# Final combine stage: five of the eight token tiles have their weighted expert rows summed on TensorE in PSUM, with a full-depth row buffer

A Trainium2 kernel in raw Bass, reviewed for correctness before it was run.

## The reference

~~~python
import math
import jax
import jax.numpy as jnp
from jax import lax
import numpy as np
D_MODEL = 1024
BATCH = 1
SEQ = 1024
DEPTH = 2
N_HEADS_A = 8
HEAD_DIM_A = 64
ROPE_DIM_A = HEAD_DIM_A // 4
DILATED_BRANCHES = ((128, 1), (512, 4), (2048, 16))
MLA_HEADS = 8
MLA_NOPE = 64
MLA_ROPE = 32
MLA_V = 64
MLA_Q_RANK = 256
MLA_KV_RANK = 128
ROPE_THETA = 500000.0
Q_BLOCK = 128
MIX_A = N_HEADS_A * HEAD_DIM_A
MIX_B = MLA_HEADS * MLA_V
ATTN_IN = 3 * MIX_A + MLA_Q_RANK + MLA_KV_RANK + MLA_ROPE
D_INNER = 2 * D_MODEL
SSD_HEADDIM = 64
SSD_HEADS = D_INNER // SSD_HEADDIM
SSD_GROUPS = 4
D_STATE = 128
D_CONV = 4
CHUNK = 256
XBC_DIM = D_INNER + 2 * SSD_GROUPS * D_STATE
SSD_IN = D_INNER + XBC_DIM + SSD_HEADS
N_GROUPS = 4
EXPERTS_PER_GROUP = 8
N_EXPERTS = N_GROUPS * EXPERTS_PER_GROUP
TOP_K_IN_GROUP = 2
D_EXPERT = 512
MOE_BLOCK = 128
NORM_EPS = 1e-6
kernel_name = 'hybrid_dilated_mla_ssd_hmoe'
def rmsnorm(x, g):
    xf = x.astype(jnp.float32)
    y = xf * lax.rsqrt(jnp.mean(xf * xf, axis=-1, keepdims=True) + NORM_EPS)
    return (y * g.astype(jnp.float32)).astype(x.dtype)
def rope_tables(positions, rot_dim):
    inv_freq = ROPE_THETA ** (-jnp.arange(0, rot_dim, 2, dtype=jnp.float32) / rot_dim)
    ang = positions.astype(jnp.float32)[..., None] * inv_freq
    return jnp.cos(ang), jnp.sin(ang)
def apply_rope(x, cos, sin):
    half = x.shape[-1] // 2
    c = cos[:, :, None, :].astype(x.dtype)
    s = sin[:, :, None, :].astype(x.dtype)
    x1, x2 = x[..., :half], x[..., half:]
    return jnp.concatenate([x1 * c - x2 * s, x2 * c + x1 * s], axis=-1)
def partial_rope(x, cos, sin):
    return jnp.concatenate([apply_rope(x[..., :ROPE_DIM_A], cos, sin), x[..., ROPE_DIM_A:]], axis=-1)
def dilated_branch(q, k, v, window, dilation):
    Bsz, S, H, Dh = q.shape
    span = window // dilation
    unit = span * dilation
    Sp = -(-S // unit) * unit
    nb = Sp // unit
    def residue_blocks(t):
        t = jnp.pad(t, ((0, 0), (0, Sp - S), (0, 0), (0, 0)))
        return t.reshape(Bsz, nb, span, dilation, H, Dh)
    def with_prev(t):
        prev = jnp.pad(t, ((0, 0), (1, 0), (0, 0), (0, 0), (0, 0), (0, 0)))[:, :-1]
        return jnp.concatenate([prev, t], axis=2)
    qs = residue_blocks(q)
    ks = with_prev(residue_blocks(k))
    vs = with_prev(residue_blocks(v))
    s = jnp.einsum('bnqrhd,bnkrhd->bnrhqk', qs, ks).astype(jnp.float32) * (Dh ** -0.5)
    qi = jnp.arange(span)[:, None]
    ki = jnp.arange(2 * span)[None, :]
    dist = qi + span - ki
    band = (dist >= 0) & (dist <= span)
    has_prev = (jnp.arange(nb)[:, None, None] > 0) | (ki[None] >= span)
    valid = band[None] & has_prev
    s = jnp.where(valid[None, :, None, None], s, -jnp.inf)
    m = jnp.max(s, axis=-1, keepdims=True)
    p = jnp.exp(s - m)
    l = jnp.sum(p, axis=-1)
    o = jnp.einsum('bnrhqk,bnkrhd->bnqrhd', p.astype(v.dtype), vs).astype(jnp.float32)
    l_q = jnp.moveaxis(l, -1, 2)
    o = o / l_q[..., None]
    lse = jnp.moveaxis(m[..., 0], -1, 2) + jnp.log(l_q)
    return o.reshape(Bsz, Sp, H, Dh)[:, :S], lse.reshape(Bsz, Sp, H)[:, :S]
def dilated_mixture_attention(q, k, v):
    outs, lses = [], []
    for window, dilation in DILATED_BRANCHES:
        o, lse = dilated_branch(q, k, v, window, dilation)
        outs.append(o)
        lses.append(lse)
    alpha = jax.nn.softmax(jnp.stack(lses), axis=0)
    return jnp.sum(alpha[..., None] * jnp.stack(outs), axis=0).astype(q.dtype)
def causal_block_attention(q, k, v):
    Bsz, S, H, Dk = q.shape
    nq = S // Q_BLOCK
    scale = Dk ** -0.5
    q_blocks = q.reshape(Bsz, nq, Q_BLOCK, H, Dk).swapaxes(0, 1)
    k_pos = jnp.arange(S)
    def one_block(args):
        qb, start = args
        s = jnp.einsum('bqhd,bkhd->bhqk', qb, k).astype(jnp.float32) * scale
        q_pos = start + jnp.arange(Q_BLOCK)
        s = jnp.where(k_pos[None, :] <= q_pos[:, None], s, -jnp.inf)
        p = jax.nn.softmax(s, axis=-1).astype(v.dtype)
        return jnp.einsum('bhqk,bkhd->bqhd', p, v)
    out = lax.map(one_block, (q_blocks, jnp.arange(nq) * Q_BLOCK))
    return out.swapaxes(0, 1).reshape(Bsz, S, H, v.shape[-1])
def hybrid_attention_mixer(h, rope_a, rope_b, w_in, q_norm, w_uq, kv_norm, w_ukv, w_out):
    Bsz, S, _ = h.shape
    proj = h @ w_in
    cuts = [MIX_A, 2 * MIX_A, 3 * MIX_A, 3 * MIX_A + MLA_Q_RANK, 3 * MIX_A + MLA_Q_RANK + MLA_KV_RANK]
    qa, ka, va, cq, ckv, kr = jnp.split(proj, cuts, axis=-1)
    qa = partial_rope(qa.reshape(Bsz, S, N_HEADS_A, HEAD_DIM_A), *rope_a)
    ka = partial_rope(ka.reshape(Bsz, S, N_HEADS_A, HEAD_DIM_A), *rope_a)
    va = va.reshape(Bsz, S, N_HEADS_A, HEAD_DIM_A)
    o_a = dilated_mixture_attention(qa, ka, va).reshape(Bsz, S, MIX_A)
    q = (rmsnorm(cq, q_norm) @ w_uq).reshape(Bsz, S, MLA_HEADS, MLA_NOPE + MLA_ROPE)
    q = jnp.concatenate([q[..., :MLA_NOPE], apply_rope(q[..., MLA_NOPE:], *rope_b)], axis=-1)
    kv = (rmsnorm(ckv, kv_norm) @ w_ukv).reshape(Bsz, S, MLA_HEADS, MLA_NOPE + MLA_V)
    k_rope = apply_rope(kr.reshape(Bsz, S, 1, MLA_ROPE), *rope_b)
    k = jnp.concatenate([kv[..., :MLA_NOPE], jnp.broadcast_to(k_rope, (Bsz, S, MLA_HEADS, MLA_ROPE))], axis=-1)
    v = kv[..., MLA_NOPE:]
    o_b = causal_block_attention(q, k, v).reshape(Bsz, S, MIX_B)
    return jnp.concatenate([o_a, o_b], axis=-1) @ w_out
def causal_depthwise_conv(u, w, b):
    width, ch = w.shape
    y = lax.conv_general_dilated(u, w[:, None, :], window_strides=(1,), padding=[(width - 1, 0)],
                                 dimension_numbers=('NWC', 'WIO', 'NWC'), feature_group_count=ch)
    return y + b
def ssd_chunked_scan(xs, dt, a, bm, cm):
    Bsz, S, H, P = xs.shape
    G, N = bm.shape[2], bm.shape[3]
    hg = H // G
    Sp = -(-S // CHUNK) * CHUNK
    nc = Sp // CHUNK
    def chunks(t):
        t = jnp.pad(t, [(0, 0), (0, Sp - S)] + [(0, 0)] * (t.ndim - 2))
        return t.reshape((Bsz, nc, CHUNK) + t.shape[2:]).swapaxes(0, 1)
    xc = chunks(xs.astype(jnp.float32).reshape(Bsz, S, G, hg, P))
    dtc = chunks(dt.reshape(Bsz, S, G, hg))
    bc = chunks(bm.astype(jnp.float32))
    cc = chunks(cm.astype(jnp.float32))
    a_g = a.reshape(G, hg)
    causal = jnp.tril(jnp.ones((CHUNK, CHUNK), dtype=bool))
    def step(state, inp):
        x, dtq, bq, cq = inp
        cs = jnp.cumsum(dtq * a_g, axis=1)
        seg = cs[:, :, None] - cs[:, None, :]
        decay = jnp.exp(jnp.where(causal[None, :, :, None, None], seg, -jnp.inf))
        xdt = x * dtq[..., None]
        cb = jnp.einsum('bign,bjgn->bijg', cq, bq)
        y = jnp.einsum('bijgh,bjghp->bighp', cb[..., None] * decay, xdt)
        y = y + jnp.einsum('bign,bghpn->bighp', cq, state) * jnp.exp(cs)[..., None]
        to_end = jnp.exp(cs[:, -1:] - cs)
        state = state * jnp.exp(cs[:, -1])[..., None, None] + jnp.einsum('bjgn,bjghp->bghpn', bq, to_end[..., None] * xdt)
        return state, y
    state0 = jnp.zeros((Bsz, G, hg, P, N), jnp.float32)
    _, ys = lax.scan(step, state0, (xc, dtc, bc, cc))
    return ys.swapaxes(0, 1).reshape(Bsz, Sp, H, P)[:, :S]
def ssd_mixer(h, w_in, conv_w, conv_b, dt_bias, a_log, d_skip, gate_norm, w_out):
    Bsz, S, _ = h.shape
    z, xbc, dt = jnp.split(h @ w_in, [D_INNER, D_INNER + XBC_DIM], axis=-1)
    xbc = jax.nn.silu(causal_depthwise_conv(xbc, conv_w, conv_b))
    xs, bm, cm = jnp.split(xbc, [D_INNER, D_INNER + SSD_GROUPS * D_STATE], axis=-1)
    xs = xs.reshape(Bsz, S, SSD_HEADS, SSD_HEADDIM)
    bm = bm.reshape(Bsz, S, SSD_GROUPS, D_STATE)
    cm = cm.reshape(Bsz, S, SSD_GROUPS, D_STATE)
    dt = jax.nn.softplus(dt.astype(jnp.float32) + dt_bias.astype(jnp.float32))
    a = -jnp.exp(a_log.astype(jnp.float32))
    y = ssd_chunked_scan(xs, dt, a, bm, cm) + d_skip.astype(jnp.float32)[:, None] * xs.astype(jnp.float32)
    y = y.reshape(Bsz, S, D_INNER) * jax.nn.silu(z.astype(jnp.float32))
    y = rmsnorm(y.reshape(Bsz, S, SSD_GROUPS, D_INNER // SSD_GROUPS), gate_norm.reshape(SSD_GROUPS, -1))
    return y.reshape(Bsz, S, D_INNER).astype(h.dtype) @ w_out
def hierarchical_moe(h, w_group, b_group, w_router, b_router, w_gate, w_up, w_down):
    Bsz, S, D = h.shape
    T = Bsz * S
    t = h.reshape(T, D)
    g_prob = jax.nn.softmax((t @ w_group).astype(jnp.float32) + b_group.astype(jnp.float32), axis=-1)
    g_val, g_idx = lax.top_k(g_prob, 1)
    e_logits = ((t @ w_router).astype(jnp.float32) + b_router.astype(jnp.float32)).reshape(T, N_GROUPS, EXPERTS_PER_GROUP)
    in_group = e_logits[jnp.arange(T), g_idx[:, 0]]
    e_val, e_idx = lax.top_k(in_group, TOP_K_IN_GROUP)
    gates = jax.nn.softmax(e_val, axis=-1) * g_val
    experts = g_idx * EXPERTS_PER_GROUP + e_idx
    tk = T * TOP_K_IN_GROUP
    flat_e = experts.reshape(tk)
    flat_g = gates.reshape(tk)
    flat_tok = jnp.repeat(jnp.arange(T, dtype=jnp.int32), TOP_K_IN_GROUP)
    order = jnp.argsort(flat_e)
    se, stok, sg = flat_e[order], flat_tok[order], flat_g[order]
    counts = jnp.bincount(flat_e, length=N_EXPERTS)
    starts = jnp.cumsum(counts) - counts
    padded = (counts + MOE_BLOCK - 1) // MOE_BLOCK * MOE_BLOCK
    pad_ends = jnp.cumsum(padded)
    pad_starts = pad_ends - padded
    dest = pad_starts[se] + jnp.arange(tk) - starts[se]
    n_blocks = -(-tk // MOE_BLOCK) + N_EXPERTS
    rows = n_blocks * MOE_BLOCK
    row_tok = jnp.zeros((rows,), jnp.int32).at[dest].set(stok)
    row_gate = jnp.zeros((rows,), jnp.float32).at[dest].set(sg)
    block_expert = jnp.minimum(jnp.searchsorted(pad_ends, jnp.arange(n_blocks) * MOE_BLOCK, side='right'), N_EXPERTS - 1)
    def expert_block(args):
        toks, gts, e = args
        xb = t[toks]
        hid = jax.nn.silu(xb @ w_gate[e]) * (xb @ w_up[e])
        return (hid @ w_down[e]) * gts[:, None].astype(xb.dtype)
    y_rows = lax.map(expert_block, (row_tok.reshape(n_blocks, MOE_BLOCK), row_gate.reshape(n_blocks, MOE_BLOCK), block_expert))
    y = jnp.zeros((T, D), h.dtype).at[row_tok].add(y_rows.reshape(rows, D).astype(h.dtype))
    return y.reshape(Bsz, S, D)
def setup_inputs(seed: int = 0) -> dict:
    key = jax.random.key(seed)
    ks = iter(jax.random.split(key, 32))
    f32 = jnp.float32
    n_even = (DEPTH + 1) // 2
    n_odd = DEPTH // 2
    def normal(shape, scale):
        return jax.random.normal(next(ks), shape, f32) * scale
    def gain(shape):
        return 1.0 + normal(shape, 0.02)
    x = normal((BATCH, SEQ, D_MODEL), 1.0)
    start = jax.random.randint(next(ks), (BATCH, 1), 0, 4096, dtype=jnp.int32)
    positions = start + jnp.arange(SEQ, dtype=jnp.int32)[None, :]
    attn_norm = gain((n_even, D_MODEL))
    w_in_attn = normal((n_even, D_MODEL, ATTN_IN), D_MODEL ** -0.5)
    mla_q_norm = gain((n_even, MLA_Q_RANK))
    w_uq = normal((n_even, MLA_Q_RANK, MLA_HEADS * (MLA_NOPE + MLA_ROPE)), MLA_Q_RANK ** -0.5)
    mla_kv_norm = gain((n_even, MLA_KV_RANK))
    w_ukv = normal((n_even, MLA_KV_RANK, MLA_HEADS * (MLA_NOPE + MLA_V)), MLA_KV_RANK ** -0.5)
    w_out_attn = normal((n_even, MIX_A + MIX_B, D_MODEL), (MIX_A + MIX_B) ** -0.5)
    ssd_norm = gain((n_odd, D_MODEL))
    w_in_ssd = normal((n_odd, D_MODEL, SSD_IN), D_MODEL ** -0.5)
    conv_w = normal((n_odd, D_CONV, XBC_DIM), D_CONV ** -0.5)
    conv_b = normal((n_odd, XBC_DIM), 0.02)
    dt0 = jnp.exp(jax.random.uniform(next(ks), (n_odd, SSD_HEADS), f32, math.log(1e-3), math.log(1e-1)))
    dt_bias = dt0 + jnp.log(-jnp.expm1(-dt0))
    a_log = jnp.log(jax.random.uniform(next(ks), (n_odd, SSD_HEADS), f32, 1.0, 16.0))
    d_skip = gain((n_odd, SSD_HEADS))
    gate_norm = gain((n_odd, D_INNER))
    w_out_ssd = normal((n_odd, D_INNER, D_MODEL), D_INNER ** -0.5)
    moe_norm = gain((DEPTH, D_MODEL))
    w_group = normal((DEPTH, D_MODEL, N_GROUPS), D_MODEL ** -0.5)
    b_group = normal((DEPTH, N_GROUPS), 0.01)
    w_router = normal((DEPTH, D_MODEL, N_EXPERTS), D_MODEL ** -0.5)
    b_router = normal((DEPTH, N_EXPERTS), 0.01)
    w_gate = normal((DEPTH, N_EXPERTS, D_MODEL, D_EXPERT), D_MODEL ** -0.5)
    w_up = normal((DEPTH, N_EXPERTS, D_MODEL, D_EXPERT), D_MODEL ** -0.5)
    w_down = normal((DEPTH, N_EXPERTS, D_EXPERT, D_MODEL), D_EXPERT ** -0.5)
    final_norm = gain((D_MODEL,))
    return {'x': x, 'positions': positions, 'attn_norm': attn_norm, 'w_in_attn': w_in_attn,
            'mla_q_norm': mla_q_norm, 'w_uq': w_uq, 'mla_kv_norm': mla_kv_norm, 'w_ukv': w_ukv,
            'w_out_attn': w_out_attn, 'ssd_norm': ssd_norm, 'w_in_ssd': w_in_ssd, 'conv_w': conv_w,
            'conv_b': conv_b, 'dt_bias': dt_bias, 'a_log': a_log, 'd_skip': d_skip,
            'gate_norm': gate_norm, 'w_out_ssd': w_out_ssd, 'moe_norm': moe_norm,
            'w_group': w_group, 'b_group': b_group, 'w_router': w_router, 'b_router': b_router,
            'w_gate': w_gate, 'w_up': w_up, 'w_down': w_down, 'final_norm': final_norm}
def reference(x, positions, attn_norm, w_in_attn, mla_q_norm, w_uq, mla_kv_norm, w_ukv, w_out_attn,
              ssd_norm, w_in_ssd, conv_w, conv_b, dt_bias, a_log, d_skip, gate_norm, w_out_ssd,
              moe_norm, w_group, b_group, w_router, b_router, w_gate, w_up, w_down, final_norm):
    rope_a = rope_tables(positions, ROPE_DIM_A)
    rope_b = rope_tables(positions, MLA_ROPE)
    for layer in range(DEPTH):
        i = layer // 2
        if layer % 2 == 0:
            x = x + hybrid_attention_mixer(rmsnorm(x, attn_norm[i]), rope_a, rope_b, w_in_attn[i],
                                           mla_q_norm[i], w_uq[i], mla_kv_norm[i], w_ukv[i], w_out_attn[i])
        else:
            x = x + ssd_mixer(rmsnorm(x, ssd_norm[i]), w_in_ssd[i], conv_w[i], conv_b[i], dt_bias[i],
                              a_log[i], d_skip[i], gate_norm[i], w_out_ssd[i])
        x = x + hierarchical_moe(rmsnorm(x, moe_norm[layer]), w_group[layer], b_group[layer],
                                 w_router[layer], b_router[layer], w_gate[layer], w_up[layer], w_down[layer])
    return rmsnorm(x, final_norm)
_drawn_inputs = setup_inputs
def setup_inputs(seed=0):
    import zlib
    import numpy as np
    out = dict(_drawn_inputs(seed))
    spreads = {}
    factors = {'attn_norm': 2.995,
     'mla_q_norm': 7.372,
     'd_skip': 160.935,
     'final_norm': 21.901,
     'mla_kv_norm': 3.864,
     'ssd_norm': 3.633,
     'conv_b': 4.314,
     'gate_norm': 5.209,
     'moe_norm': 2.783,
     'b_group': 7.535,
     'b_router': 5.154}
    for name, (base, spread) in spreads.items():
        noise = np.random.default_rng([zlib.crc32(name.encode()), seed]).standard_normal(out[name].shape)
        drawn = base * np.exp(spread * noise) if base else spread * noise
        out[name] = jnp.asarray(drawn.astype(out[name].dtype))
    for name, factor in factors.items():
        out[name] = (out[name] * factor).astype(out[name].dtype)
    return out
~~~

## The kernel before

This version passed the check below.

Parts that the change does not touch are left out, as marked.

~~~python
import math
from contextlib import ExitStack
import numpy as np
import concourse.bass as bass
from concourse import mybir
F32 = mybir.dt.float32
I32 = mybir.dt.int32
F32R = mybir.dt.float32r
ALU = mybir.AluOpType
ACT = mybir.ActivationFunctionType
AX = mybir.AxisListType
P = 128
D = 1024
S = 1024
NT = S // P
ND = D // P
HALF = 512
EPS = 1e-6
NEG = -1e30
HA, DH, ROPE_A = 8, 64, 16
HB, NOPE, ROPE_B, DV = 8, 64, 32, 64
KB = NOPE + ROPE_B
QR, KVR = 256, 128
MIX_A = HA * DH
ATTN_IN = 3 * MIX_A + QR + KVR + ROPE_B
THETA = 500000.0
BRANCHES = ((128, 1), (512, 4), (2048, 16))
DI, HS, G, N, HD = 2048, 32, 4, 128, 64
HG = HS // G
XBC = DI + 2 * G * N
SSD_IN = DI + XBC + HS
CONV = 4
NG, EPG, NE, DE = 4, 8, 32, 512
NL = NG + NE
NBLK = NE + 2 * S // P
MAGIC = 1.5 * 2.0 ** 23
NO_ROW = 8192
PIECE = D * DE // P // 2
RAW_SLOTS, SPLIT_SLOTS = 6, 4
KIND_OF = ('gate', 'gate', 'up', 'up') * 2 + ('down',) * 4
BLOCK_OF = (0,) * 4 + (1,) * 4 + (0, 0, 1, 1)
V_ATTN, V_MOE, V_SSD = 0, ND, 3 * ND
V_QN = 4 * ND
V_KVN = V_QN + QR // P
V_GATE = V_KVN + 1
V_BR = V_GATE + DI // P
V_DTB = V_BR + 2 * NL
V_ALOG = V_DTB + HS
V_DSKIP = V_ALOG + HS
NV = V_DSKIP + HS
NFREQ = ROPE_A + ROPE_B
C_ID = 0
C_FREQ = C_ID + P
C_EARLY = C_FREQ + NFREQ
C_MASKA = C_EARLY
C_MASKB = C_MASKA + S
C_UPPER = C_MASKB + S
C_STRICT = C_UPPER + P
C_ONES = C_STRICT + P
C_IOTA = C_ONES + P
C_TOK = C_IOTA + P
C_DESC = C_TOK + 2 * NT
C_GDESC = C_DESC + EPG
C_BLK = C_GDESC + NG
NC_ = C_BLK + (NBLK - NE)
# ... lines 66 to 86 left out
PRIMED = 4
class Stage:
# ... lines 89 to 93 left out
    def sb(self, name, shape, dt=F32):
        return self.ctx.enter_context(self.nc.sbuf_tensor(f"{self.name}_{name}", shape, dt))
    def ps(self, name, shape, dt=F32):
        return self.ctx.enter_context(self.nc.psum_tensor(f"{self.name}_{name}", shape, dt))
    def sem(self, name):
        s = self.nc.alloc_semaphore(f"{self.name}_{name}")
# ... lines 100 to 114 left out
def split_product(nc, out, left, right, start, stop):
# ... lines 116 to 118 left out
    return nc.tensor.matmul(out, ll, rh, start=False, stop=stop)
def keep_busy(nc, K, out, n):
    for _ in range(n):
        nc.tensor.transpose(out, K.ident, K.ident)
# ... lines 123 to 129 left out
LOW = QR + KVR + ROPE_B
BLOCKS = ((0, MIX_A), (MIX_A, MIX_A), (3 * MIX_A, LOW), (2 * MIX_A, MIX_A))
Q_BLK, K_BLK, L_BLK, V_BLK = range(4)
def project_stage(nc, K, A, F):
    UNITS = [(b, t) for b in range(len(BLOCKS)) for t in range(NT)]
    NU, NQK = len(UNITS), 2 * NT
    NW = ND * len(BLOCKS)
    RAW, RING, TOK, BANKS = 6, 9, 3, 3
    with Stage(nc, "proj") as st:
        HH, HL = (st.sb(n, [P, ND, S], F32R) for n in ("x_high", "x_low"))
# ... lines 140 to 176 left out
        PIECES = NW + len(later)
# ... lines 178 to 196 left out
        def _(sp):
# ... lines 198 to 205 left out
            def store(i):
                b, t = divmod(i, NT)
                sp.wait_ge(kept, i + 1)
                dst = (K.QA, K.KA)[b].rearrange("(i a) r n -> (a r) i n", a=2)
                sp.dma_start(dst[:, :, tile(t)], cols[i % 2][:, :, :]).then_inc(stored[i % 2], 16)
            sp.dma_start(K.consts[:, 0:C_EARLY], A["consts"][:, 0:C_EARLY]).then_inc(consts_in, 16)
            x_tile(0)
# ... lines 213 to 240 left out
        def _(pe):
# ... lines 242 to 279 left out
            for u, (b, t) in enumerate(UNITS):
                multiply(u)
                if u == 0:
                    pe.wait_ge(pos_cast, 1)
                    nc.tensor.transpose(pp[:, 0, 0:NT], posf[:, :], K.ident[0:NT, 0:NT]).then_inc(pos_turned, 1)
                    pe.wait_ge(vecs_in, 16)
                    nc.tensor.transpose(pp[0:2 * ND, 1, :], K.vecs[:, V_MOE:V_MOE + 2 * ND], K.ident).then_inc(gains_turned, 1)
                if 0 <= u - 2 < NQK:
                    turn(u - 2)
        @block.scalar
        def _(act):
            def split_high(n):
                _, g, high, _ = piece(n)
                act.wait_ge(raw_loaded[n % RAW], 16 * (n // RAW + 1))
                if RING <= n < NW:
# ... lines 295 to 297 left out
                    else:
                        act.wait_ge(done, (b + 1) * NT)
                nc.scalar.activation(high, raw_of(n), ACT.Copy, scale=K.vecs[:, g:g + 1]).then_inc(w_high, 1)
            def take_root(t):
                act.wait_ge(mean, t + 1)
# ... lines 303 to 307 left out
            def evict(u):
# ... lines 309 to 321 left out
                else:
                    act.wait_ge(squares, NT)
                    act.wait_ge(x_turned, 2 * NT)
                    out = K.X[:, t, 0:MIX_A]
                nc.scalar.activation(out, pm[u % BANKS][:, 0:w], ACT.Copy, scale=rstd[:, t:t + 1]).then_inc(evicted, 1)
            act.wait_ge(one, 1)
            nc.scalar.activation(spare[:, :], spare[:, :], ACT.Sqrt)
# ... lines 329 to 353 left out
        def _(dve):
            V = nc.vector
# ... lines 356 to 409 left out
            def keep(i):
# ... lines 411 to 413 left out
                if i < NT:
                    V.tensor_scalar(cols[i % 2][:, :, :], pt[i % 2][:, :, :], -DH ** -0.5, None, ALU.mult).then_inc(kept, 1)
                else:
                    V.tensor_copy(cols[i % 2][:, :, :], pt[i % 2][:, :, :]).then_inc(kept, 1)
            def square_low(t):
                dve.wait_ge(evicted, L_BLK * NT + t + 1)
# ... lines 420 to 473 left out
def mla_stage(nc, K, A, F):
    with Stage(nc, "mla") as st:
# ... lines 476 to 560 left out
        def _(act):
# ... lines 562 to 569 left out
            for t in range(NT + 1):
                if t + 1 < NT:
                    high(t + 1)
                if t < NT:
# ... lines 574 to 576 left out
                    nc.scalar.activation(q[t % 2][:, :, :].rearrange("p h n -> p (h n)"), pq[:, 0:HB * KB], ACT.Copy,
                                         scale=-KB ** -0.5).then_inc(q_kept, 1)
                    act.wait_ge(kv_done, t + 1)
                    nc.scalar.activation(K.X[:, t, MIX_A:], pkv[:, 1, :], ACT.Copy).then_inc(v_kept, 1)
# ... lines 581 to 586 left out
        def _(dve):
            V = nc.vector
# ... lines 589 to 617 left out
def attention_stage(nc, K, early_dma):
    PAIRS = (HA + HB) // 2
    STEPS = [(p, t) for p in range(PAIRS) for t in range(NT)]
    NS, RING, BANKS, EARLY = len(STEPS), 4, 2, HALF // P
    with Stage(nc, "att") as st:
# ... lines 623 to 671 left out
        def _(pe):
# ... lines 673 to 695 left out
            def turn(s, a):
                n, t = 2 * s + a, STEPS[s][1]
                pe.wait_ge(exped, n + 1)
                for half in range(1 + (t >= 4)):
# ... lines 700 to 707 left out
                    for j in range(first, min(t + 1, first + 4)):
                        last = nc.tensor.transpose(tp[u % BANKS][:, j - first, :], pr[n % RING][:, j * P:(j + 1) * P], K.ident)
                    last.then_inc(t_hi if half else t_lo, 1)
            def weigh(s):
                p, t = STEPS[s]
# ... lines 713 to 722 left out
                for a in range(2):
                    r = (2 * s + a) % RING
                    last = nc.tensor.matmul(ov[s % 2][a * DH:(a + 1) * DH, 1, :], rden[:, r:r + 1].to_broadcast([P, DH]), K.ident,
                                            start=True, stop=True)
                last.then_inc(summed, 1)
            for s in range(NS + 2):
                if s < NS:
# ... lines 730 to 737 left out
        def _(dve):
# ... lines 739 to 749 left out
            def keep_low(s, a):
                n, c = 2 * s + a, min(STEPS[s][1] + 1, 4)
                dve.wait_ge(t_lo, n + 1)
                if s >= 2:
                    dve.wait_ge(summed, s - 1)
                nc.vector.tensor_copy(pT[s % 2][a][:, 0:c, :], tp[place[(n, 0)] % BANKS][:, 0:c, :]).then_inc(lo_kept, 1)
            def invert(s):
                dve.wait_ge(exped, 2 * s + 2)
                if s >= 2:
                    dve.wait_ge(summed, s - 1)
                r = 2 * s % RING
                nc.vector.reciprocal(rden[:, r:r + 2], den[:, r:r + 2]).then_inc(recip, 1)
# ... lines 762 to 778 left out
        def _(act):
# ... lines 780 to 787 left out
            def keep_high(s, a):
# ... lines 789 to 792 left out
                if s >= 2:
                    act.wait_ge(summed, s - 1)
                nc.scalar.activation(pT[s % 2][a][:, 4:t + 1, :], tp[place[(n, 1)] % BANKS][:, 0:t - 3, :], ACT.Copy).then_inc(hi_kept, 1)
            def keep_spread(s):
                act.wait_ge(summed, s + 1)
                if s >= 2:
                    act.wait_ge(out_ok, s - 1)
# ... lines 800 to 811 left out
def out_stage(nc, K, A):
    with Stage(nc, "out") as st:
# ... lines 814 to 826 left out
        def _(sp):
            for t in range(NT):
                if t >= 2:
                    sp.wait_ge(added, t - 1)
                sp.dma_start(x[t % 2][:, :], A["x"][t * P:(t + 1) * P, :]).then_inc(x_loaded[t % 2], 16)
            sp.dma_start(K.gain[:, :], K.G[0].partition_broadcast(P)).then_inc(gain_in, 16)
            sp.wait_ge(gain_in, 16)
        @block.tensor
        def _(pe):
            for t in range(NT):
                pe.wait_ge(o_low, t + 1)
                if t >= 2:
                    pe.wait_ge(added, t - 1)
                for k in range(ND):
                    if t == 0:
# ... lines 842 to 848 left out
        def _(act):
# ... lines 850 to 853 left out
            def square(t):
                act.wait_ge(added, t + 1)
                if t:
                    act.wait_ge(squares, t)
# ... lines 858 to 870 left out
        def _(dve):
# ... lines 872 to 876 left out
            V = nc.vector
# ... lines 878 to 882 left out
            for t in range(NT):
                dve.wait_ge(done, t + 1)
                dve.wait_ge(x_loaded[t % 2], 16 * (t // 2 + 1))
                nc.vector.tensor_tensor(K.X[:, t, :], x[t % 2][:, :], py[t % 2][:, :], ALU.add).then_inc(added, 1)
                if t + 2 < NT:
                    low(t + 2)
# ... lines 889 to 899 left out
def attention_layer(nc, K, A):
    with Stage(nc, "attn_layer") as outer:
        ctx, K.wo_loaded = outer.ctx, outer.sem("wo_loaded")
        def sb(name, shape):
            return ctx.enter_context(nc.sbuf_tensor(name, shape, F32))
# ... lines 905 to 907 left out
        with ExitStack() as early:
            def tmp(name, shape, dt=F32):
                return early.enter_context(nc.sbuf_tensor(name, shape, dt))
            F = Names()
# ... lines 912 to 922 left out
DT, DTA, CS, ECS, TOEND, ETOT, SKIP = range(7)
DTE = DTA
def ssd_project_stage(nc, K, A):
    LEFT, GW, CPG = CONV - 1, DI // G, DI // G // P
    TILES = [n for g in range(G) for n in (DI // P + g, DI // P + G + g, *range(CPG * g, CPG * (g + 1)))]
    PER = CPG + 2
    NTILES, RAW, PAR, BANKS, RING = len(TILES), 3, range(2), 4, 3
    UNITS = []
# ... lines 931 to 933 left out
    NU = len(UNITS)
    place = {u: n for n, u in enumerate(UNITS)}
    QZ = ND // 2
    PIECES = [('gate', 0, q) for q in range(QZ)] + [('tile', 0, 0), ('dt', 0, 0), ('tile', 1, 0)]
    WHEN = [-1] * (QZ + 2) + [QZ]
    FIRST = QZ + 2
# ... lines 940 to 949 left out
    PIECES, WHEN = [PIECES[n] for n in order], [WHEN[n] for n in order]
    number = {p: n for n, p in enumerate(PIECES)}
    splits = {u: [n for n in range(len(PIECES)) if WHEN[n] == u] for u in range(-1, NU)}
    with Stage(nc, "sproj") as st:
        raw = [K.gain[:, :], st.sb("raw1", [P, D]), K.pre[:, 4 * S + 2 * (LEFT + S):5 * S + 2 * (LEFT + S)]]
        with ExitStack() as early:
            hn = [early.enter_context(nc.sbuf_tensor(f"sproj_hn{a}", [P, D], F32))[:, :] for a in PAR]
# ... lines 957 to 1011 left out
        def _(sp):
# ... lines 1013 to 1016 left out
            def rows_of(t):
                for k in PAR:
                    if t >= RING:
                        sp.wait_ge(added[k], t - RING + 1)
                    r = k * S + t * P
                    sp.dma_start(rows[k][t % RING], K.Y[r:r + P, :]).then_inc(got[k][t % RING], 16)
            load(0)
            rows_of(1)
# ... lines 1025 to 1036 left out
            for v in range(0, NU + 2):
# ... lines 1038 to 1055 left out
                if v == NU - 4:
                    sp.wait_ge(sums_stored, 32)
                    sp.wait_ge(w_low, len(PIECES))
                    for a in PAR:
                        sp.wait_ge(c_stored[a], 16 * (NTILES // 2))
# ... lines 1061 to 1119 left out
        def _(act):
# ... lines 1121 to 1156 left out
            def square(t):
                act.wait_ge(added[1], t + 1)
                if t:
                    act.wait_ge(squares, t)
                nc.scalar.activation(junk, K.X[:, t, :], ACT.Square, accum_out=ss[:, t:t + 1]).then_inc(squares, 1)
            def take_root(t):
                act.wait_ge(mean, t + 1)
                nc.scalar.activation(ss[:, t:t + 1], ss[:, t:t + 1], ACT.Sqrt).then_inc(root, 1)
            def scale(t):
                act.wait_ge(inverted, t + 1)
                if t >= 2:
                    act.wait_ge(x_turned, t - 1)
                nc.scalar.activation(hn[t % 2], K.X[:, t, :], ACT.Copy, scale=rstd[:, t:t + 1]).then_inc(scaled, 1)
            def high_x(t):
                act.wait_ge(x_turned, t + 1)
# ... lines 1172 to 1242 left out
        def _(dve):
# ... lines 1244 to 1265 left out
            def convolve(i):
# ... lines 1267 to 1273 left out
                for n in range(1, CONV):
                    dve.wait_ge(steps, (CONV - 1) * i + n)
                    last = V.scalar_tensor_tensor(out=acc[a][:, :], in0=u[a][:, n:n + S], scalar=tap[:, t, n:n + 1], in1=acc[a][:, :],
                                                  op0=ALU.mult, op1=ALU.add)
                    last.then_inc(steps if n < CONV - 1 else convolved, 1)
            def step_sizes():
                step(V.tensor_copy(H[:, SKIP, :, :], per_head(V_DSKIP)))
# ... lines 1281 to 1310 left out
            def add(t, k):
                if t == 0:
                    dve.wait_ge(K.y_in[k], 16)
                else:
                    dve.wait_ge(got[k][t % RING], 16 * (t // RING + (t % RING > 0)))
                if k:
                    dve.wait_ge(added[0], t + 1)
                V.scalar_tensor_tensor(out=K.X[:, t, :], in0=rows[k][t % RING], scalar=K.weight[:, k, t:t + 1],
                                       in1=K.X[:, t, :], op0=ALU.mult, op1=ALU.add).then_inc(added[k], 1)
            def average(t):
                dve.wait_ge(squares, t + 1)
# ... lines 1322 to 1391 left out
def scan_stage(nc, K, A, early_dma):
    GW, KT = HG * HD, HG * HD // P
    ITEMS = [(g, c) for g in range(G) for c in range(NT)]
    NI, RING, LOAD = len(ITEMS), 4, 4
    with Stage(nc, "scan") as st:
        PAR = range(2)
# ... lines 1398 to 1472 left out
        def _(pe):
            def front(n):
# ... lines 1475 to 1484 left out
                for k in range(KT):
                    nc.tensor.transpose(px[n % 2][:, k * P:(k + 1) * P], xT[r][:, k, tok], K.ident)
                nc.tensor.transpose(pbt[:, 0:P], bT[r][:, tok], K.ident).then_inc(x_turned, 1)
            def back(n):
                (g, c), a = ITEMS[n], n % 2
# ... lines 1490 to 1518 left out
        def _(act):
# ... lines 1520 to 1537 left out
            for n, (g, c) in enumerate(ITEMS):
# ... lines 1539 to 1545 left out
                if n % LOAD == LOAD - 1 and q * LOAD < NI:
                    act.dma_start(sums[q % 2][:, :, :], spread_sums(q)).then_inc(sums_loaded[q % 2], 16)
                nc.scalar.activation(dec[a][:, :, :], dec[a][:, :, :], ACT.Exp, scale=-1.0).then_inc(e_ok, 1)
                if n + 1 < NI:
                    falls(n + 1)
# ... lines 1551 to 1558 left out
        def _(dve):
            V = nc.vector
# ... lines 1561 to 1611 left out
        def _(pool):
            Q = nc.gpsimd
# ... lines 1614 to 1638 left out
def ssd_out_stage(nc, K, A):
    NK, GP = DI // P // 2, G // 2
    PASSES = 2
    ITEMS = PASSES * NT
    with Stage(nc, "sout") as st:
# ... lines 1644 to 1667 left out
        def _(act):
            def square(n):
                t = n % NT
                act.wait_ge(added, n + 1)
                if t:
                    act.wait_ge(squares, t)
# ... lines 1674 to 1676 left out
            def weights(half, first, last):
# ... lines 1678 to 1680 left out
                for k in range(first, last):
                    g = V_GATE + half * NK + k
                    nc.scalar.activation(wh[:, k, :], w[:, k, :], ACT.Copy, scale=K.vecs[:, g:g + 1]).then_inc(w_high, 1)
            weights(0, 0, EARLY)
            for n in range(ITEMS):
# ... lines 1686 to 1699 left out
        def _(dve):
            V = nc.vector
            def scale(n):
                half, t = n // NT, n % NT
                dve.wait_ge(y_loaded[n % 2], (n // 2 + 1) * 16)
                r = K.ss[:, t, half * GP:(half + 1) * GP].unsqueeze(2).to_broadcast([P, GP, DI // G])
                V.tensor_tensor(y[n % 2][:, :, :], y[n % 2][:, :, :], r, ALU.mult).then_inc(scaled, 1)
            def add(n):
                t = n % NT
                dve.wait_ge(done, n + 1)
                if n >= NT:
                    dve.wait_ge(added, n - NT + 1)
                V.tensor_tensor(K.X[:, t, :], K.X[:, t, :], py[n % 2][:, :], ALU.add).then_inc(added, 1)
            V.tensor_scalar(K.ss[:, :, :], K.ss[:, :, :], 1.0 / (DI // G), EPS, ALU.mult, ALU.add).then_inc(mean, 1)
            dve.wait_ge(root, 1)
# ... lines 1715 to 1748 left out
        def _(pe):
# ... lines 1750 to 1760 left out
            for n in range(ITEMS):
# ... lines 1762 to 1765 left out
                if n >= 2:
                    pe.wait_ge(added, n - 1)
                a = n % 2
                for k in range(NK):
# ... lines 1770 to 1778 left out
def ssd_layer(nc, K, A):
    with Stage(nc, "ssd_layer") as outer:
        ctx, K.wo_loaded = outer.ctx, outer.sem("wo_loaded")
        def sb(name, shape):
            return ctx.enter_context(nc.sbuf_tensor(name, shape, F32))
        K.heads, K.ss = sb("heads", [P, 7, NT, HS]), sb("gate_ss", [P, NT, G])
        W = HG * HALF
        X = HG * HD // P * HALF
# ... lines 1787 to 1797 left out
        with ExitStack() as early:
            K.HH, K.HL = (early.enter_context(nc.sbuf_tensor(f"ssd_{n}", [P, ND, S], F32R)) for n in ("high", "low"))
# ... lines 1800 to 1808 left out
def plan_stage(nc, K, A, layer, M, first_weights):
    C, T2, RING, CH = K.consts, 2 * NT, 4, 2 * P
    PACK = 4096
    HALVES = P // 2 + NL
    with Stage(nc, f"plan{layer}") as st:
# ... lines 1814 to 1819 left out
        L = st.sb("L", [P, NT, NL])
# ... lines 1821 to 1852 left out
        def _(sp):
# ... lines 1854 to 1858 left out
            for t in range(NT):
                if t >= 2:
                    sp.wait_ge(rows, t - 1)
                sp.dma_start(K.HN[t * P:(t + 1) * P, :], hn[t % RING]).then_inc(stored[t % RING], 16)
            first_weights(sp)
# ... lines 1864 to 1880 left out
        def _(pe):
            def turn(t):
                if t >= 2:
                    pe.wait_ge(rows, t - 1)
                    pe.wait_ge(kept, t - 1)
                for j in range(ND):
                    last = nc.tensor.transpose(tp[t % 2][:, j, :], hn[t % RING][:, j * P:(j + 1) * P], K.ident)
                last.then_inc(turned, 1)
            def logits_of(j):
# ... lines 1890 to 1895 left out
                last.then_inc(by_expert, 1)
            def keep_busy(n):
                for _ in range(n):
                    nc.tensor.matmul(tp[0][:, 0:4, :], K.ident, C[:, C_UPPER:C_UPPER + HALF], start=True, stop=True)
# ... lines 1900 to 1953 left out
        def _(dve):
            step = Chain(dve, chain)
            V = nc.vector
# ... lines 1957 to 1971 left out
            V.tensor_scalar(rstd[:, NT - 1:], K.ssq[:, NT - 1:], 1.0 / D, EPS, ALU.mult, ALU.add).then_inc(mean, 1)
            V.tensor_tensor(fold[:, :], K.ident[0:HALVES, 0:NL], K.ident[0:HALVES, P // 2:P // 2 + NL], ALU.add).then_inc(fold_ok, 1)
            for t in range(2, NT):
                if t == NT - 1:
# ... lines 1976 to 1981 left out
                V.scalar_tensor_tensor(out=hn[t % RING].rearrange("p (j m) -> p j m", j=2), in0=paired(K.X[:, t, :]),
                                       scalar=rstd[:, t:t + 1], in1=paired(gf[:, :]), op0=ALU.mult, op1=ALU.mult).then_inc(rows, 1)
            dve.wait_ge(logits, NT // 2)
            bias = K.vecs[:, V_BR + layer * NL:V_BR + (layer + 1) * NL].unsqueeze(1).to_broadcast([P, NT, NL])
# ... lines 1986 to 2009 left out
            whole(more[:, :], more[:, :], P)
            V.tensor_tensor_reduce(diag[:, :], more[:, :], K.ident[:, 0:NE], 1.0, 0.0, ALU.mult, ALU.add, mine[:, :]).then_inc(mine_ok, 1)
            step(V.memset(before[:, 0, :], 0.0))
            for t in range(NT - 1):
# ... lines 2014 to 2054 left out
def expert_stage(nc, K, A, layer, M):
    Y = K.Y
    FK = DE // P
    PIECES, AHEAD = 12, 3
    HALF_K = ND // 2
    with Stage(nc, f"moe{layer}") as st:
# ... lines 2061 to 2112 left out
        def _(pool):
# ... lines 2114 to 2121 left out
            def scatter(i, a):
                pool.wait_ge(stored[a], i * 16 + 16)
                nc.gpsimd.tensor_copy(back[a][:, :], M.rows[:, bass.ds(i * 2 + a, 1)]).then_inc(ready[a], 1)
                pool.wait_ge(ready[a], i + 1 + PRIMED)
                pool.wait_ge(y_kept, i * 2 + a + 1 + PRIMED)
# ... lines 2127 to 2152 left out
        def _(pe):
# ... lines 2154 to 2181 left out
            def turn_h(i, a):
                pe.wait_ge(hid_ok, i * 2 + a + 1 + PRIMED)
                pe.wait_ge(h_low, i * 2 + a + PRIMED)
                for j in range(FK):
                    last = nc.tensor.transpose(ph[:, j, :], hid[:, j * P:(j + 1) * P], K.ident)
                last.then_inc(h_turned, 1)
            def round_(i, more):
# ... lines 2189 to 2220 left out
            for a in range(2):
                pe.wait_ge(gathered[a], 16)
                for j in range(ND):
                    last = nc.tensor.transpose(turned_first(a)[:, j, :], xg[a][:, j * P:(j + 1) * P], K.ident)
                last.then_inc(x_turned, 2)
            keep_busy(nc, K, ph[:, 0, :], 10)
            with pe.Fori(0, n) as i:
                round_(i, True)
# ... lines 2229 to 2294 left out
        def _(dve):
# ... lines 2296 to 2300 left out
            def low_x(i, a, half):
                part = slice(half * FK, (half + 1) * FK)
                dve.wait_ge(x_high, i * 4 + (2 * a + half + 1) + PRIMED)
                nc.vector.tensor_tensor(xl[a][:, part, :], px[:, :, :], bits(xh[a][:, part, :]), ALU.subtract).then_inc(x_low, 1)
# ... lines 2305 to 2317 left out
                then(1)
                then(2)
                then(3)
                hidden(i, 0)
                if more:
                    low_x(i + 1, 0, 0)
                then(4)
                then(5)
                low_h(i, 0)
                if more:
                    low_x(i + 1, 0, 1)
                then(6)
                then(7)
                hidden(i, 1)
                if more:
                    low_x(i + 1, 1, 0)
                then(8)
                low_h(i, 1)
                then(9)
                if more:
                    low_x(i + 1, 1, 1)
                then(10)
                then(11)
            shape = [P, NBLK - NE, NE]
            V, C = nc.vector, K.consts
            V.tensor_tensor(owner, M.upto[:, :].unsqueeze(1).to_broadcast(shape),
                            C[:, C_BLK:C_BLK + NBLK - NE].unsqueeze(2).to_broadcast(shape), ALU.is_le).then_inc(owners, 1)
            dve.wait_ge(owners, 1)
            V.tensor_reduce(ownerf, owner, AX.X, ALU.add).then_inc(owners, 1)
            dve.wait_ge(owners, 2)
            V.tensor_scalar(ownerf, ownerf, float(NE - 1), None, ALU.min).then_inc(owners, 1)
            dve.wait_ge(owners, 3)
            V.tensor_copy(M.plan[:, 1 + NE:], ownerf).then_inc(planned, 1)
            low(0, 0)
            for a in range(2):
                dve.wait_ge(x_high, 2 * (a + 1) + PRIMED)
                nc.vector.tensor_tensor(xl[a][:, :, :], turned_first(a), bits(xh[a][:, :, :]), ALU.subtract).then_inc(x_low, 2)
                low(0, 1 + a)
            with dve.Fori(0, n) as i:
                round_(i, True)
            round_(n, False)
def combine_stage(nc, K, name, final=None):
    RING, OUT = 4, 4
    with Stage(nc, name) as st:
        rows = [[K.y_rows[k]] + [st.sb(f"rows{k}{a}", [P, D])[:, :] for a in range(1, RING)] for k in range(2)]
        junk, spare = st.sb("junk", [P, D]), st.sb("spare", [P, 1])
        ss, rstd = st.sb("ss", [P, NT]), st.sb("rstd", [P, NT])
        hn = [st.sb(f"hn{a}", [P, D]) for a in range(OUT)]
        whole = [st.sb(f"whole{a}", [P, ND, P]) for a in range(2)] if final is None else None
        gf = K.gain
        tp = [st.ps(f"tp{a}", [P, ND, P]) for a in range(2)] if final is None else None
        got = [[st.sem(f"got{k}{a}") for a in range(RING)] for k in range(2)]
        added = [st.sem(f"added{k}") for k in range(2)]
        squares, mean, root, inverted, scaled, turned, kept, high_ok, lowered = (st.sem(n) for n in (
            "squares", "mean", "root", "inverted", "scaled", "turned", "kept", "high_ready", "lowered"))
        stored = [st.sem(f"stored{a}") for a in range(OUT)]
        block = st.block()
        def parts(t):
            return [slice(0, D)] if t < NT - 1 else [slice(0, HALF), slice(HALF, D)]
        @block.sync
        def _(sp):
            for t in range(1, NT):
                for k in range(2):
                    if t >= RING:
                        sp.wait_ge(added[k], t - RING + 1)
                    r = k * S + t * P
                    sp.dma_start(rows[k][t % RING], K.Y[r:r + P, :]).then_inc(got[k][t % RING], 16)
        @block.vector
        def _(dve):
            V = nc.vector
            def add(t, k):
                if t == 0:
                    dve.wait_ge(K.y_in[k], 32)
                else:
                    dve.wait_ge(got[k][t % RING], 16 * (t // RING + (t % RING > 0)))
                if k:
                    dve.wait_ge(added[0], t + 1)
                V.scalar_tensor_tensor(out=K.X[:, t, :], in0=rows[k][t % RING], scalar=K.weight[:, k, t:t + 1],
                                       in1=K.X[:, t, :], op0=ALU.mult, op1=ALU.add).then_inc(added[k], 1)
            def average(t):
                dve.wait_ge(squares, t + 1)
                V.tensor_scalar(ss[:, t:t + 1], ss[:, t:t + 1], 1.0 / D, EPS, ALU.mult, ALU.add).then_inc(mean, 1)
            def invert(t):
                dve.wait_ge(root, t + 1)
                V.reciprocal(rstd[:, t:t + 1], ss[:, t:t + 1]).then_inc(inverted, 1)
            def finish(t):
                if final is not None:
                    if t == 0:
                        dve.wait_ge(K.final_in, 16)
                    dve.wait_ge(inverted, t + 1)
                    if t >= OUT:
                        dve.wait_ge(stored[t % OUT], 16 * (t // OUT))
                    for cols in parts(t):
                        V.scalar_tensor_tensor(out=hn[t % OUT][:, cols], in0=K.X[:, t, cols], scalar=rstd[:, t:t + 1], in1=gf[:, cols],
                                               op0=ALU.mult, op1=ALU.mult).then_inc(scaled, 1)
                    return
                dve.wait_ge(turned, t + 1)
                if t >= 2:
                    dve.wait_ge(lowered, t - 1)
                g = K.vecs[:, V_SSD:V_SSD + ND].unsqueeze(2).to_broadcast([P, ND, P])
                V.tensor_tensor(whole[t % 2][:, :, :], tp[t % 2][:, :, :], g, ALU.mult).then_inc(kept, 1)
            for t in range(NT + 3):
                if t < NT:
                    add(t, 0)
                if 2 <= t < NT + 2:
                    invert(t - 2)
                if t < NT:
                    add(t, 1)
                if 1 <= t < NT + 1:
                    average(t - 1)
                if t >= 3:
                    finish(t - 3)
        @block.scalar
        def _(act):
            def square(t):
                act.wait_ge(added[1], t + 1)
                if t:
                    act.wait_ge(squares, t)
                nc.scalar.activation(junk[:, :], K.X[:, t, :], ACT.Square, accum_out=ss[:, t:t + 1]).then_inc(squares, 1)
            def take_root(t):
                act.wait_ge(mean, t + 1)
                nc.scalar.activation(ss[:, t:t + 1], ss[:, t:t + 1], ACT.Sqrt).then_inc(root, 1)
            def scale(t):
                act.wait_ge(inverted, t + 1)
                if t >= 2:
                    act.wait_ge(turned, t - 1)
                nc.scalar.activation(hn[t % 2][:, :], K.X[:, t, :], ACT.Copy, scale=rstd[:, t:t + 1]).then_inc(scaled, 1)
            def high(t):
                act.wait_ge(kept, t + 1)
                nc.scalar.activation(K.HH[:, :, t * P:(t + 1) * P], whole[t % 2][:, :, :], ACT.Copy).then_inc(high_ok, 1)
            def store(t):
                for n, cols in enumerate(parts(t)):
                    act.wait_ge(scaled, t + 1 + n)
                    act.dma_start(K.out[t * P:(t + 1) * P, cols], hn[t % OUT][:, cols]).then_inc(stored[t % OUT], 16)
            nc.scalar.activation(spare[:, :], K.ones[:, 0:1], ACT.Sqrt)
            for t in range(NT + 4):
                if t < NT:
                    square(t)
                if 1 <= t < NT + 1:
                    take_root(t - 1)
                if final is not None:
                    if t >= 4:
                        store(t - 4)
                    continue
                if 2 <= t < NT + 2:
                    scale(t - 2)
                if 3 <= t < NT + 3:
                    high(t - 3)
            if final is not None:
                for a in range(OUT):
                    act.wait_ge(stored[a], 16 * (NT // OUT + (a == OUT - 1)))
                act.nop()
        @block.tensor
        def _(pe):
            if final is not None:
                return
            for t in range(NT):
                pe.wait_ge(scaled, t + 1)
                if t >= 2:
                    pe.wait_ge(kept, t - 1)
                for j in range(ND):
                    last = nc.tensor.transpose(tp[t % 2][:, j, :], hn[t % 2][:, j * P:(j + 1) * P], K.ident)
                last.then_inc(turned, 1)
        @block.gpsimd
        def _(pool):
            if final is not None:
                return
            for t in range(NT):
                pool.wait_ge(high_ok, t + 1)
                cols = slice(t * P, (t + 1) * P)
                nc.gpsimd.tensor_tensor(K.HL[:, :, cols], whole[t % 2][:, :, :], bits(K.HH[:, :, cols]), ALU.subtract).then_inc(lowered, 1)
def moe_layer(nc, K, A, layer):
    M = Names()
    with Stage(nc, f"moes{layer}") as st:
        M.raw = [st.sb(f"raw{j}", [P, PIECE]) for j in range(RAW_SLOTS)]
        M.raw_loaded = [st.sem(f"raw_loaded{j}") for j in range(RAW_SLOTS)]
        M.plan, M.upto = st.sb("plan", [P, 1 + NBLK], I32), st.sb("upto", [P, NE])
        M.tokens, M.rows = st.sb("tokens", [P, NBLK + 4], I32), st.sb("rows", [P, NBLK], I32)
        source = {kind: A[f"w_{kind}"][layer].rearrange("e (k p j) n -> e p k (j n)", p=P, j=2) for kind in ("gate", "up")}
        source['down'] = A["w_down"][layer].rearrange("e (k p) n -> e p k n", p=P)
        def piece(c, e):
            w = source[KIND_OF[c]]
            k = w.shape[2] // 2
            return w[bass.ds(e, 1), :, c % 2 * k:(c % 2 + 1) * k, :].rearrange("a p k n -> p (a k) n")
        def place(c):
            return M.raw[c % RAW_SLOTS][:, :].rearrange("p (k n) -> p k n", n=D)
        M.piece, M.place = piece, place
        def first_weights(sp):
            for c in range(RAW_SLOTS):
                sp.dma_start(place(c), piece(c, BLOCK_OF[c])).then_inc(M.raw_loaded[c], 16)
        M.xg = [st.sb(f"xg{a}", [P, D]) for a in range(2)]
        M.gathered = [st.sem(f"gathered{a}") for a in range(2)]
        M.w_high, M.w_low, M.w_used = (st.sem(n) for n in ("w_high_ready", "w_low_ready", "w_used"))
        M.x_turned, M.x_high, M.x_low = (st.sem(n) for n in ("x_turned", "x_high_ready", "x_low_ready"))
        M.h_turned, M.h_high, M.h_low = (st.sem(n) for n in ("h_turned", "h_high_ready", "h_low_ready"))
        M.silu_done, M.hid_ok, M.y_kept = (st.sem(n) for n in ("silu_done", "hidden", "y_kept"))
        M.picked, M.ready = ([st.sem(f"{n}{a}") for a in range(2)] for n in ("picked", "back_ready"))
        M.primed = [M.w_high, M.w_low, M.w_used, M.x_turned, M.x_high, M.x_low, M.h_turned, M.h_high, M.h_low,
# ... lines 2516 to 2518 left out
def program(nc, A, out):
    K = Names()
    Stage.spent = []
    K.out = out
    K.QA = nc.dram_tensor("QA", (HA, DH, S), F32).ap()
    K.KA = nc.dram_tensor("KA", (HA, DH, S), F32).ap()
    K.QB = nc.dram_tensor("QB_", (HB, KB, S), F32).ap()
    K.KB = nc.dram_tensor("KB_", (HB, KB, S), F32).ap()
    K.HN = nc.dram_tensor("HN", (S, D), F32).ap()
    K.Z, K.YS = (nc.dram_tensor(n, (S, DI), F32).ap() for n in ("Z", "YS"))
    K.XC = nc.dram_tensor("XC", (XBC // P, P, S), F32).ap()
    K.CSR = nc.dram_tensor("CSR", (HS, S), F32).ap()
    K.G = nc.dram_tensor("G", (2, D), F32).ap()
    K.unused = nc.dram_tensor("unused", (2 * P, 4), I32).ap()
    K.Y = nc.dram_tensor("Y", (2 * S, D), F32).ap()
    with ExitStack() as ctx:
        def sb(name, shape):
            return ctx.enter_context(nc.sbuf_tensor(name, shape, F32))
        K.X, K.consts, K.vecs = sb("X", [P, NT, D]), sb("consts", [P, NC_]), sb("vecs", [P, NV])
        K.gain = sb("gain", [P, D])
        K.ssq, K.weight = sb("ssq", [P, NT]), sb("weight", [P, 2, NT])
        c = K.consts
        K.ident = c[:, C_ID:C_ID + P]
        K.maskA, K.maskB = c[:, C_MASKA:C_MASKA + S], c[:, C_MASKB:C_MASKB + S]
        K.y_rows = K.hn_first = [K.maskA, K.maskB]
# ... lines 2544 to 2554 left out
def arrange(inputs):
    a = {k: np.asarray(v) for k, v in inputs.items()}
    def columns(v):
        return v.reshape(-1, P).T
    def rows(v):
        return np.broadcast_to(v.reshape(1, -1), (P, v.size))
    vecs = [columns(a["attn_norm"][0]), columns(a["moe_norm"][0]), columns(a["moe_norm"][1]), columns(a["ssd_norm"][0]),
            columns(a["mla_q_norm"][0]), columns(a["mla_kv_norm"][0]), columns(a["gate_norm"][0])]
    for layer in range(2):
        vecs += [rows(a["b_group"][layer]), rows(a["b_router"][layer])]
    vecs += [rows(a["dt_bias"][0]), rows(a["a_log"][0]), rows(a["d_skip"][0])]
    uq = a["w_uq"][0].reshape(QR, HB, KB)
    conv = np.concatenate([a["conv_w"][0], a["conv_b"][0][None]], axis=0)
# ... lines 2568 to 2580 left out
def declare(nc, arrays):
    A = {n: nc.dram_tensor(f"in_{n}", v.shape, mybir.dt.from_np(v.dtype), kind="ExternalInput").ap() for n, v in arrays.items()}
    out = nc.dram_tensor("out", (S, D), F32, kind="ExternalOutput").ap()
# ... lines 2584 to 2593 left out
~~~

## The change

The last combine adds two weighted expert rows per token into the residual, which cost two VectorE passes per tile. For tiles 1, 2, 4, 5 and 6, ScalarE now builds diagonal matrices from the routing weights, and TensorE multiplies each by the matching row tile, accumulating both in PSUM. VectorE then needs one add per tile. All row tiles get their own buffer so every load is issued at once, and a burst of transposes, meant to warm TensorE, comes before the products.

~~~diff
--- before.py
+++ after.py
@@ -2356,17 +2356,23 @@
             with dve.Fori(0, n) as i:
                 round_(i, True)
             round_(n, False)
 def combine_stage(nc, K, name, final=None):
-    RING, OUT = 4, 4
+    RING, OUT = (4 if final is None else NT), 4
+    BY_PE = () if final is None else (1, 2, 4, 5, 6)
+    SUMS = 3
     with Stage(nc, name) as st:
         rows = [[K.y_rows[k]] + [st.sb(f"rows{k}{a}", [P, D])[:, :] for a in range(1, RING)] for k in range(2)]
         junk, spare = st.sb("junk", [P, D]), st.sb("spare", [P, 1])
         ss, rstd = st.sb("ss", [P, NT]), st.sb("rstd", [P, NT])
         hn = [st.sb(f"hn{a}", [P, D]) for a in range(OUT)]
         whole = [st.sb(f"whole{a}", [P, ND, P]) for a in range(2)] if final is None else None
         gf = K.gain
         tp = [st.ps(f"tp{a}", [P, ND, P]) for a in range(2)] if final is None else None
+        ps = None if final is None else [st.ps(f"ps{a}", [P, D]) for a in range(SUMS)]
+        warm = None if final is None else st.ps("warm", [P, P])
+        factor = None if final is None else st.sb("factor", [P, 2 * len(BY_PE), P])
+        factors, summed = st.sem("factors"), st.sem("summed")
         got = [[st.sem(f"got{k}{a}") for a in range(RING)] for k in range(2)]
         added = [st.sem(f"added{k}") for k in range(2)]
         squares, mean, root, inverted, scaled, turned, kept, high_ok, lowered = (st.sem(n) for n in (
             "squares", "mean", "root", "inverted", "scaled", "turned", "kept", "high_ready", "lowered"))
@@ -2385,14 +2391,19 @@
         @block.vector
         def _(dve):
             V = nc.vector
             def add(t, k):
+                if t in BY_PE:
+                    if k:
+                        dve.wait_ge(summed, BY_PE.index(t) + 1)
+                        V.tensor_tensor(K.X[:, t, :], K.X[:, t, :], ps[BY_PE.index(t) % SUMS][:, :], ALU.add).then_inc(added[k], 1)
+                    return
                 if t == 0:
                     dve.wait_ge(K.y_in[k], 32)
                 else:
                     dve.wait_ge(got[k][t % RING], 16 * (t // RING + (t % RING > 0)))
                 if k:
-                    dve.wait_ge(added[0], t + 1)
+                    dve.wait_ge(added[0], sum(1 for s in range(t + 1) if s not in BY_PE))
                 V.scalar_tensor_tensor(out=K.X[:, t, :], in0=rows[k][t % RING], scalar=K.weight[:, k, t:t + 1],
                                        in1=K.X[:, t, :], op0=ALU.mult, op1=ALU.add).then_inc(added[k], 1)
             def average(t):
                 dve.wait_ge(squares, t + 1)
@@ -2449,8 +2460,11 @@
                 for n, cols in enumerate(parts(t)):
                     act.wait_ge(scaled, t + 1 + n)
                     act.dma_start(K.out[t * P:(t + 1) * P, cols], hn[t % OUT][:, cols]).then_inc(stored[t % OUT], 16)
             nc.scalar.activation(spare[:, :], K.ones[:, 0:1], ACT.Sqrt)
+            for n, t in enumerate(BY_PE):
+                for k in range(2):
+                    nc.scalar.activation(factor[:, 2 * n + k, :], K.ident, ACT.Copy, scale=K.weight[:, k, t:t + 1]).then_inc(factors, 1)
             for t in range(NT + 4):
                 if t < NT:
                     square(t)
                 if 1 <= t < NT + 1:
@@ -2469,8 +2483,20 @@
                 act.nop()
         @block.tensor
         def _(pe):
             if final is not None:
+                keep_busy(nc, K, warm[:, :], 32)
+                for n, t in enumerate(BY_PE):
+                    pe.wait_ge(factors, 2 * n + 2)
+                    if n >= SUMS:
+                        pe.wait_ge(added[1], BY_PE[n - SUMS] + 1)
+                    for k in range(2):
+                        pe.wait_ge(got[k][t], 16)
+                        for h in range(2):
+                            cols = slice(h * HALF, (h + 1) * HALF)
+                            last = nc.tensor.matmul(ps[n % SUMS][:, cols], factor[:, 2 * n + k, :], rows[k][t][:, cols],
+                                                    start=(k == 0), stop=(k == 1))
+                    last.then_inc(summed, 1)
                 return
             for t in range(NT):
                 pe.wait_ge(scaled, t + 1)
                 if t >= 2:
~~~

## The check

The check is the build for the chip, then a run in the instruction-level simulator with its race detector on. The run must end, and the outputs must be finite and agree with the reference within bounds. The ways it can end:

A. it passes
B. a data race: two accesses to the same memory (SBUF, PSUM or DRAM) that nothing orders, a PSUM bank conflict among them
C. a semaphore race: a wait that different increments can meet, or an increment or clear that is not ordered with a wait and can change what the wait sees
D. deadlock or hang: instructions wait on each other for ever, whether the build finds the cycle, the simulator stops, or the run times out
E. NaN or inf turns up in an output or on the way
F. wrong values: finite, but they differ from the reference by more than the check allows
G. a read of memory that was never written or still holds another tile's data, or an access out of bounds
H. the build refuses the kernel: no space, an operand or instruction that the hardware rules do not allow, or a check of the builder such as low-precision accumulation
I. the chip stops the program with an error

## The review, before the run

Only the path with `final` set changes behaviour. With `final=None`, `BY_PE` is empty, `RING` stays 4, and the new wait count `sum(1 for s in range(t + 1) if s not in BY_PE)` reduces to `t + 1`.

**Counts on `added`.** PE tiles skip `added[0]` and increment `added[1]` once.
- `added[0]` is raised for tiles 0, 3 and 7, and the waits ask for 1, 2 and 3.
- `added[1]` still rises once per tile in tile order, so `act.wait_ge(added[1], t + 1)` in `square` keeps its meaning.
- SP's waits on `added` vanish, since `t >= RING` is never true with `RING` 8. Each row tile has its own buffer, so none is needed.

**Reuse of PSUM sums.** `ps[n % SUMS]` serves products n = 0..4 in slots 0, 1, 2, 0, 1.
- n = 3 waits `added[1] >= BY_PE[0] + 1 = 2`, reached once VectorE has read slot 0 for tile 1.
- n = 4 waits for 3, reached after tile 2.
- VectorE's index `BY_PE.index(t) % SUMS` selects the same slot. It waits `summed >= index + 1`, raised by the last of four matmuls; these complete in order.

**Deadlock.** VectorE at tile 5 needs `summed` 4. That product needs `added[1]` 2, raised at tile 1. ScalarE issues all ten factor copies before its first wait, so PE's `factors` waits of 2, 4, 6, 8 and 10 are met. No cycle exists.

**Loads.** `got[k][t]` has eight semaphores per k, those of tiles 1 to 7 each raised by one DMA to 16. PE waits 16 on the five tiles it uses. VectorE's formula gives 16 for tiles 3 and 7. Tile 0 still uses `K.y_in`. Reads of `K.Y` already began without an in-stage wait in the old version (tiles 1 to 3), so the ordering after the scatters is inherited.

**Banks and accumulation.** Each `ps` is [128, 1024] fp32, two banks; three take six, and `warm` takes a seventh. The halves write separate banks. `start=(k == 0)` on half 1 therefore cannot clear half 0's written bits, which the Trainium skill's "PSUM — Partial Sum Buffer" limits to the bank and quadrants written. Each matmul is 512 fp32 columns, one bank. VectorE's add takes one PSUM and one SBUF input, the same form as the add in `out_stage`.

**SBUF.**
- Rows take 14 × 4 KiB = 56, `hn` 16, `junk` 4 and `factor` 5 KiB, about 81 KiB.
- `X`, `consts`, `vecs` and `gain` hold about 48 KiB.
- Even if the MoE layer's 48 KiB of `raw` and 8 KiB of `xg` were still held, the sum is near 186 KiB, under the roughly 208 KiB usable.

**Math.** `factor` is the identity scaled per partition by `K.weight[:, k, t:t + 1]`, so its transpose times the rows scales row p by its own weight. `K.ident` sits at column 0 of `consts`, outside the masks that `y_rows` overwrites. Operands are plain fp32, not fp32r. Off-diagonal zeros meet finite rows, since all of `K.Y` was read by the old version too. Routing is already decided, so a small rounding change cannot flip an expert.

**ScalarE.** A Copy with a per-partition scale appears elsewhere. `factor` slices are written once, and `K.weight` is only read here.

**End of stage.** Every loaded `got` semaphore is waited by PE or VectorE. Output stores and their final waits are unchanged.

**Least trusted place.** The stage now takes a larger part of SBUF, and PE writes PSUM with no in-stage wait, immediately after `expert_stage`. That leans on the barrier at the end of a block, in the omitted `Stage` class. The same reliance exists in the old version: SP's first loads wrote reused SBUF without a wait. The semaphore pool also grows by ten, to 33 in this stage, which matters if the omitted class never recycles them.

Chances: A 91%, B 3%, C 1%, D 1%, E 0.5%, F 1%, G 0.5%, H 1.5%, I 0.5%.

Forecast: A

## The result

The version passed the check. It also gave the right result on a Trainium2 chip.

## Which parts matter

Each of these was run through the same check:

- the change without its part at lines 2389 to 2389 (from `if t == 0:`) of the kernel before: failed with a data race ("RaceCondition: Single-core race (core 0) / READ(X) without proper synchronization with prior op WRITE(X) which is DVE instruction #2163, but this READ is only synchronized with DVE instructions through #2161. / Prior Instruction I-18421 : DVE TensorScalarPtr wait:S[comb1_got01]>=16 out=[dt.float32@X_set+1024:[[8192, 128], [1, 1024]]] in=[dt.float32@comb1_rows01_set:[[1024, 128], [1, 1024]], dt.float32@weight_set+1:[[16, 128], [1, 1]], dt.float32@X_set+1024:[[8192, 128], [1, 1024]]] op0=AluOpType.mult reverse0=False op1=AluOpType.add reverse1=False apply_")
- the change without its part at lines 2473 to 2473 (from `return`) of the kernel before: deadlocked ("DeadlockException: Deadlock detected! / simulate(): machine quiescent with 12 timeline(s) still parked — deadlock: /   core 0 I-18421: parked on SemWait { wait: SyncWait { sync_type: semaphore, id: 106, ant_name: Some("comb1_summed"), wait_mode: sem_ge_imm, wait_value: Some(1), wait_reg: None }, receive_overhead_ns: 7 }")

## Why

The version passed, and two further runs show two parts of the change that carry weight.

**The counts on `added[0]`.** Tiles in `BY_PE` no longer raise `added[0]`, because `add(t, k)` returns early for them. The remaining tiles 0, 3 and 7 raise it to 1, 2 and 3. `dve.wait_ge(added[0], sum(1 for s in range(t + 1) if s not in BY_PE))` asks for exactly those values.

The first run dropped the early return and kept the new count. Every tile then took the two-pass path. At tile 1, `add(1, 1)` waited for `added[0]` 1, which `add(0, 0)` had already met, while `add(1, 0)` raises it to 2.

The message names the prior write: `comb1_rows01_set`, `weight_set+1` and `X_set+1024`, which is `k` 0, tile 1. VectorE's order in the stage is `add(0, 0)`, `add(0, 1)`, `add(1, 0)`, `add(1, 1)`. If `add(1, 0)` is #2163, then #2161 is `add(0, 0)`, which fits "only synchronized with DVE instructions through #2161". The printed text does not name the reader; `add(1, 1)` follows from the count.

So skip and count are one edit in two places. Skipping while keeping `t + 1` should hang instead: tile 3 would wait for 4 when only 2 increments can have occurred (not run).

**The handoff from TensorE.** In VectorE's code, `add(0, 0)` and `add(0, 1)` come first, then `add(1, 1)` with `dve.wait_ge(summed, BY_PE.index(t) + 1)`, which asks for 1. The only increment is `last.then_inc(summed, 1)` in TensorE's block. The second run left that block out, so TensorE returned at once and VectorE parked on `comb1_summed` with `wait_value: Some(1)`. That is a missing producer, not a cycle.

With the block present, `summed` rises once per tile, after the last of four matmuls. TensorE completes matmuls in program order, so one increment covers all four.

**Reuse of `ps`.** Products 3 and 4 reuse slots 0 and 1. `pe.wait_ge(added[1], BY_PE[n - SUMS] + 1)` asks for 2 and 3. VectorE raises `added[1]` once per tile in tile order, so those values mean that tiles 1 and 2 have been read out. Without the `+ 1`, product 3 would need only tile 0's add and could overwrite a slot not yet read (not run).

**Factors.** TensorE waits `factors` 2n + 2, after both slices for product n. ScalarE makes all ten before `square(0)`, its first wait, so no cycle runs through it.

**Row buffers.** With `RING` equal to `NT`, SP's wait on `added[k]` is never emitted. This matters because `added[0]` now stops at 3. At depth 4, the load of tile 6 would wait for `added[0]` 3, which only tile 7 raises (not run); TensorE's `got[k][t]` would already be out of range at tile 4.

**Accumulation.** Each half of a slot fills one bank, so `start=(k == 0)` on the second half leaves the first half's written bits alone.

**Not settled.** No run shows how close the SBUF total is to the limit, or what orders the stage after the expert stage; the `Stage` class is partly left out. No skill page states TensorE's product precision for plain fp32. The pass shows only that the error stays within the bounds.

## On a chip

The check counts a PSUM bank conflict between unordered accesses as a data race, and none was reported. On the chip, the Trainium skill's "PSUM — Partial Sum Buffer" says, such a collision raises an error and colliding reads return wrong data. The waits on `summed` and `added[1]` keep TensorE's writes and VectorE's reads of each slot apart, and the version gave the right result on a Trainium2 chip. Nothing shown says how many chip runs that covers.

## The review in hindsight

The review forecast the pass correctly. The deciding step was the count on `added`: "`added[0]` is raised for tiles 0, 3 and 7, and the waits ask for 1, 2 and 3." The run without the early return shows that this agreement is what keeps the two passes over one tile ordered. The review's account of `summed`, index plus one and raised by the last of four matmuls, covers the handoff whose removal deadlocked.

It also closed the reuse of the sums with real numbers, 2 and 3.

There is one real gap. On numerics it wrote "Operands are plain fp32, not fp32r" and gave no precision for that product. Neither the code nor a skill page says how precisely TensorE multiplies plain fp32. The supportable argument was the other one it gave, that routing is already decided, so a small rounding change cannot flip an expert.

Its least trusted place, space in SBUF and the order after the expert stage, held in the passing run. Neither of the two runs with a part left out tests it.

## What to carry to other kernels

When a change lets some trips skip an increment, recount every wait on that semaphore by the trips that still raise it. Here a reduced count without the matching skip let one VectorE pass read a tile without waiting for the previous pass's write to it, on the same engine. When work moves to another engine, find every line that raises the new handoff semaphore; with none, the consumer parks at its first wait.
